# A change to a kernel

A Trainium2 kernel in Tile for eight cores. Each change is traced through the code before it is run; then its result is given, and at the end why.

## The inputs

From the reference program:

~~~python
D_MODEL = 1024
BATCH = 1
SEQ = 256
DEPTH = 2
D_PLE = 256
D_POOL = 512
D_CONV = D_MODEL - D_POOL
POOL_WINDOWS = (2, 4, 8, 16)
N_POOL_GROUPS = len(POOL_WINDOWS)
POOL_GROUP_DIM = D_POOL // N_POOL_GROUPS
CONV_WIDTH = 31
D_IN_PROJ = D_POOL + 2 * D_CONV
D_FF_DENSE = 2816
N_EXPERTS = 8
TOP_K = 2
D_FF_EXPERT = 3584
N_DENSE = (DEPTH + 1) // 2
N_MOE = DEPTH // 2
DEEPNORM_ALPHA = (2.0 * DEPTH) ** 0.25
DEEPNORM_BETA = (8.0 * DEPTH) ** -0.25
LN_EPS = 1e-5
kernel_name = "hybrid_pool_conformer_moe_deepnorm"
_drawn_inputs = setup_float32
def setup_float32(seed: int = 0) -> dict:
    key = jax.random.key(0)
    ks = iter(jax.random.split(key, 32))
    f32 = jnp.float32
    def nrm(shape, scale):
        return jax.random.normal(next(ks), shape, f32) * scale
    def gain(shape):
        return 1.0 + nrm(shape, 0.02)
    L = DEPTH
    return {
        "x": nrm((BATCH, SEQ, D_MODEL), 1.0),
        "p": nrm((DEPTH, BATCH, SEQ, D_PLE), 1.0),
        "w_in": nrm((L, D_MODEL, D_IN_PROJ), D_MODEL ** -0.5),
        "pool_w": nrm((L, N_POOL_GROUPS, POOL_GROUP_DIM, POOL_GROUP_DIM), POOL_GROUP_DIM ** -0.5),
        "pool_scale": gain((L, D_POOL)),
        "conv_w": nrm((L, CONV_WIDTH, D_CONV), CONV_WIDTH ** -0.5),
        "conv_b": nrm((L, D_CONV), 0.02),
        "conv_ln_g": gain((L, D_CONV)),
        "conv_ln_b": nrm((L, D_CONV), 0.02),
        "conv_pw": nrm((L, D_CONV, D_CONV), D_CONV ** -0.5),
        "w_out": nrm((L, D_MODEL, D_MODEL), DEEPNORM_BETA * D_MODEL ** -0.5),
        "ln1_g": gain((L, D_MODEL)),
        "ln1_b": nrm((L, D_MODEL), 0.02),
        "dense_w1": nrm((N_DENSE, D_MODEL, D_FF_DENSE), D_MODEL ** -0.5),
        "dense_w3": nrm((N_DENSE, D_MODEL, D_FF_DENSE), D_MODEL ** -0.5),
        "dense_w2": nrm((N_DENSE, D_FF_DENSE, D_MODEL), DEEPNORM_BETA * D_FF_DENSE ** -0.5),
        "router_w": nrm((N_MOE, D_MODEL, N_EXPERTS), D_MODEL ** -0.5),
        "exp_w1": nrm((N_MOE, N_EXPERTS, D_MODEL, D_FF_EXPERT), D_MODEL ** -0.5),
        "exp_w3": nrm((N_MOE, N_EXPERTS, D_MODEL, D_FF_EXPERT), D_MODEL ** -0.5),
        "exp_w2": nrm((N_MOE, N_EXPERTS, D_FF_EXPERT, D_MODEL), DEEPNORM_BETA * D_FF_EXPERT ** -0.5),
        "ln2_g": gain((L, D_MODEL)),
        "ln2_b": nrm((L, D_MODEL), 0.02),
        "ple_gate_w": nrm((L, D_MODEL, D_MODEL), D_MODEL ** -0.5),
        "ple_w": nrm((L, D_PLE, D_MODEL), DEEPNORM_BETA * D_PLE ** -0.5),
    }
def setup_float32(seed=0):
    import zlib
    import numpy as np
    out = dict(_drawn_inputs(seed))
    spreads = {}
    factors = {'pool_scale': 7.327, 'conv_b': 5.899, 'conv_ln_g': 7.109, 'conv_ln_b': 8.0}
    for name, (base, spread) in spreads.items():
        noise = np.random.default_rng([zlib.crc32(name.encode()), seed]).standard_normal(out[name].shape)
        drawn = base * np.exp(spread * noise) if base else spread * noise
        out[name] = __import__('jax').numpy.asarray(drawn.astype(out[name].dtype))
    for name, factor in factors.items():
        out[name] = (out[name] * factor).astype(out[name].dtype)
    return out
def setup_inputs():
    return {k: jnp.asarray(v).astype(jnp.bfloat16) for k, v in setup_float32(0).items()}
~~~

## The kernel

This version passes the check below. Parts that the changes do not touch are left out, as marked.

~~~python
import numpy as np
import ml_dtypes
from concourse import mybir
import concourse.bass as bass
ACT = mybir.ActivationFunctionType
OP = mybir.AluOpType
BF = mybir.dt.bfloat16
F32 = mybir.dt.float32
F32R = mybir.dt.float32r
AX = mybir.AxisListType
ALPHA = 4.0 ** 0.25
EPS = 1e-5
G = [list(range(8))]
def input_shard_spec():
    c = ("core_a", "core_b", "hbm")
    return {
        "pool_w": (None, ("core_a", "core_b"), None, "hbm"),
        "pool_scale": (None, c),
        "conv_w": (None, None, c),
        "conv_b": (None, c),
        "dense_w1": (None, None, c),
        "dense_w3": (None, None, c),
# ... lines 23 to 43 left out
def kernel(tc, ins, outs):
# ... lines 45 to 47 left out
    band_d = nc.inline_tensor(band_np, name="c_band")
    pid = nc.sync.partition_id()
    pidv = nc.vector.partition_id()
    chain = []
    gates = []
    DEPTH = 5
    SY = mybir.DependencyInfo(mybir.DependencyClass.Sync, mybir.DependencyReason.DATA)
    def load(out, in_):
        d = nc.sync.dma_start(out=out, in_=in_)
        chain.append(d)
        return d
    def wload(out, in_):
        d = nc.sync.dma_start(out=out, in_=in_)
        if len(chain) >= DEPTH:
            tc.add_manual_dep(d.ins, chain[-DEPTH].ins.name, SY, reason="pace")
        while gates:
            tc.add_manual_dep(d.ins, gates.pop().ins.name, SY, reason="gate")
        chain.append(d)
        return d
    from contextlib import ExitStack
    with ExitStack() as es:
# ... lines 69 to 74 left out
        pp = es.enter_context(tc.psum_pool(name="ps", bufs=4))
# ... lines 76 to 80 left out
        x_nat = xp.tile([128, 2, 1024], BF, name="x_nat", tag="X")
        xv = ins["x"][0].rearrange("(b p) c -> p b c", p=128)
        misc = cp.tile([128, 520], BF, name="misc")
# ... lines 84 to 91 left out
        def load_vg(i, f, halves=(0, 1)):
            if 0 in halves:
                win[i] = wp.tile([128, 8, 128], BF, name="win_vg", tag="win_vg")
            src = ins["w_in"][i].rearrange("(k p) c -> p k c", p=128)
            for q in halves:
                f(win[i][:, :, 64 * q : 64 * q + 64], src[:, :, bass.ds(pid * 64 + 512 * (q + 1), 64)])
        def load_wpl(i, f):
            src = ins["w_in"][i].rearrange("(k p) c -> p k c", p=128)
            wpl = wp.tile([128, 8, 128], BF, name="win_p", tag="win_p")
            f(wpl[:], src[:, :, bass.ds((pid // 2) * 128, 128)])
            winp[i] = wpl
        load_vg(0, load)
        load_wpl(0, load)
        cw = cp.tile([31, 2, 64], BF, name="cw")
        nc.scalar.dma_start(out=cw[:], in_=ins["conv_w"].rearrange("i k c -> k i c"))
        band = cp.tile([128, 2, 256], BF, name="band")
        load(band[:], band_d[bass.ds(pid // 2, 1), :, :, :].rearrange("o p b t -> p (o b) t"))
        GBO = cp.tile([2, 2, 128], BF, name="GBO")
        for q, n in enumerate(("ln2_g", "ln2_b")):
            nc.sync.dma_start(out=GBO[q : q + 1], in_=ins[n][:, bass.ds(pid * 128, 128)].unsqueeze(0))
        vecB = cp.tile([36, 128], BF, name="vecB")
        nc.gpsimd.memset(vecB[:], 0.0)
# ... lines 114 to 117 left out
        vecA = cp.tile([64, 128], BF, name="vecA")
        for j, n in enumerate(("ln1_g", "ln1_b", "ln2_g", "ln2_b")):
            nc.gpsimd.dma_start(out=vecA[16 * j : 16 * j + 16, :], in_=ins[n].rearrange("i (k c) -> (i k) c", c=128))
        p_nat = cp.tile([128, 2, 2, 256], BF, name="p_nat")
        nc.gpsimd.dma_start(out=p_nat[:], in_=ins["p"][:, 0].rearrange("i (b t) c -> t i b c", t=128))
        rw8 = cp.tile([8, 128, 8], BF, name="rw8")
        nc.gpsimd.dma_start(out=rw8[:], in_=ins["router_w"][0].rearrange("(k p) e -> k p e", p=128))
        plw, WM, WC = [None] * 2, [None] * 2, [None] * 2
        def load_mix(i, rest=True):
            t = a2.tile([128, 64], BF, name="plw", tag="plw")
            wload(t[:], ins["pool_w"][i, 0])
            plw[i] = t
            t = wp.tile([128, 8, 1024], BF, name="WM", tag="WM")
            srcw = ins["w_out"][i, 0:512].rearrange("(r p) c -> p r c", p=64)
            for h in range(2):
                wload(t[0:64, 4 * h : 4 * h + 4], srcw[:, 4 * h : 4 * h + 4])
            WM[i] = t
            if rest:
                load_cpw(i)
            WC[i] = wp.tile([128, 4, 1024], BF, name="WC", tag="WC")
        def load_cpw(i):
            wload(WM[i][64:128, :, 0:512], ins["conv_pw"][i].rearrange("(r p) c -> p r c", p=64))
        def load_wc(i, h):
            srcw = ins["w_out"][i, 512:1024].rearrange("(k p) c -> p k c", p=128)
            wload(WC[i][:, 2 * h : 2 * h + 2], srcw[:, 2 * h : 2 * h + 2])
        load_mix(0)
        DN = wp.tile([128, 8704], BF, name="DN", tag="DN")
# ... lines 145 to 147 left out
        def load_dense():
            wload(dw1, ins["dense_w1"][0].rearrange("(k p) c -> p k c", p=128))
            wload(dw3, ins["dense_w3"][0].rearrange("(k p) c -> p k c", p=128))
        def load_dw2a():
            wload(dw2[:, 0:2, :], ins["dense_w2"][0, 0:256].rearrange("(k p) c -> p k c", p=128))
        def load_dw2b():
            wload(dw2[0:96, 2, :], ins["dense_w2"][0, 256:352])
        ple_w = [None] * 2
        def load_ple(i):
            g = wp.tile([128, 8, 128], BF, name="gw", tag="gw")
            w = wp.tile([128, 2, 128], BF, name="pw", tag="pw")
            wload(g[:], ins["ple_gate_w"][i].rearrange("(k p) c -> p k c", p=128)[:, :, bass.ds(pid * 128, 128)])
            wload(w[:], ins["ple_w"][i].rearrange("(k p) c -> p k c", p=128)[:, :, bass.ds(pid * 128, 128)])
            ple_w[i] = g, w
        ew = []
        pieces = [(c, j, q) for c in range(14) for j in range(3) for q in range(2)]
        def load_pieces(n):
            for _ in range(int(2 * n)):
                c, j, q = pieces.pop(0)
                if j == 0 and q == 0:
                    ew.append((
                        ep.tile([128, 8, 256], BF, name="ew1", tag="ew1"),
                        ep.tile([128, 8, 256], BF, name="ew3", tag="ew3"),
                        ep.tile([128, 2, 1024], BF, name="ew2", tag="ew2"),
                    ))
                t = ew[c][j]
                if j < 2:
                    src = ins[("exp_w1", "exp_w3")[j]][0, 0, :, c * 256 : (c + 1) * 256].rearrange("(k p) f -> p k f", p=128)
                    wload(t[:, 4 * q : 4 * q + 4], src[:, 4 * q : 4 * q + 4])
                else:
                    r = c * 256 + q * 128
                    wload(t[:, q], ins["exp_w2"][0, 0, r : r + 128, :])
        onesb = cp.tile([128, 128], BF, name="onesb")
        nc.vector.memset(onesb[:], 1.0)
        ones512 = cp.tile([128, 128], BF, name="ones512")
        nc.vector.memset(ones512[:], 1.0 / 512)
        ones1024 = cp.tile([128, 128], BF, name="ones1024")
        nc.vector.memset(ones1024[:], 1.0 / 1024)
        po = [[acc_p.tile([128, 512], F32, name=f"po{jb}{q}") for q in range(2)] for jb in range(2)]
        def warm(n, rhs=None):
            for _ in range(n):
                if rhs is None:
                    nc.tensor.matmul(
                        po[0][0][:].rearrange("p (a f) -> p a f", a=4), onesb[:], onesb[:].unsqueeze(1).to_broadcast([128, 4, 128]),
                        start=True, stop=True,
                    )
                else:
                    nc.tensor.matmul(
                        po[0][0][:].rearrange("p (a f) -> p a f", a=2), onesb[:], rhs.unsqueeze(1).to_broadcast([128, 2, 256]),
                        start=True, stop=True,
                    )
        warm(6)
        sls = []
        for q in range(3):
            t = cp.tile([128, 256], F32, name=f"esl{q}")
            nc.gpsimd.memset(t[:], 0.0)
            sls.append(t)
        I2 = cp.tile([128, 64], BF, name="I2")
        nc.vector.tensor_add(I2[:], ident[:, 0:64], ident[:, 64:128])
        wT = cp.tile([128, 2, 16], BF, name="wT")
        nc.vector.memset(wT[:], 0.0)
        D = []
        def build_D(i, eng):
            d = cp.tile([128, 16, 64], BF, name=f"D{i}")
            eng.tensor_tensor(
                d[:],
                I2[:].unsqueeze(1).to_broadcast([128, 16, 64]),
                wT[:, i, :].unsqueeze(2).to_broadcast([128, 16, 64]),
                OP.mult,
            )
            D.append(d)
        X = xp.tile([128, 8, 256], BF, name="X0", tag="X")
        for q in range(4):
            pt = pp.tile([128, 2, 256], BF, name="pt", tag="mm")
# ... lines 222 to 225 left out
            if q % 2 == 0:
                nc.vector.tensor_copy(X[:, 2 * q : 2 * q + 2, :], pt[:])
            else:
                nc.scalar.copy(X[:, 2 * q : 2 * q + 2, :], pt[:])
        pt = pp.tile([64, 2, 32], BF, name="ptc", tag="mm")
# ... lines 231 to 235 left out
        VA = cp.tile([128, 64], F32, name="VA")
        VB = cp.tile([128, 36], F32, name="VB")
        VAb = cp.tile([128, 64], BF, name="VAb")
        m01 = cp.tile([128, 2], F32, name="m01")
        pT = []
        rwf = cp.tile([128, 8, 8], F32, name="rwf")
        RW = cp.tile([1, 3, 11], F32, name="RW")
        def params_b():
            pt = pp.tile([128, 36], BF, name="ptv", tag="mm")
            nc.tensor.transpose(pt[:], vecB[:], ident[0:36, 0:36])
            nc.vector.tensor_copy(VB[:], pt[:])
        def params_a():
            pt = pp.tile([128, 64], BF, name="ptv", tag="mm")
            nc.tensor.transpose(pt[:], vecA[:], ident[0:64, 0:64])
            nc.vector.tensor_copy(VA[:], pt[:])
            nc.vector.tensor_copy(VAb[:], pt[:])
            nc.vector.tensor_copy(m01[:], ident[:, 0:2])
            params_p()
            own_tokens(X, xf0)
            load_wc(0, 0)
            load_wc(0, 1)
            load_dense()
            load_dw2b()
        def params_p():
            build_D(1, nc.gpsimd)
            for i in range(2):
                pt = pp.tile([128, 2, 256], BF, name="ptp", tag="mm")
                for k in range(2):
                    for b in range(2):
                        nc.tensor.transpose(pt[:, k, b * 128 : (b + 1) * 128], p_nat[:, i, b, k * 128 : (k + 1) * 128], ident)
                t = cp.tile([128, 2, 256], BF, name=f"pT{i}")
                nc.vector.tensor_scalar(t[:], pt[:], 0.5, None, OP.mult)
                pT.append(t)
        def params_r():
            pt = pp.tile([128, 8, 8], BF, name="ptr", tag="mm")
            for e in range(8):
                nc.tensor.transpose(pt[:, e, :], rw8[:, :, e], ident[0:8, 0:8])
            nc.vector.tensor_copy(rwf[:].rearrange("p k e -> p e k"), pt[:])
            for q in range(2):
                nc.vector.memset(po[1][q][:], 0.0)
        cgbs = []
        def params_c():
            cgb = pp.tile([1, 2, 8], F32, name="cgb", tag="mm")
            for q in range(2):
                for k in range(8):
                    c = 8 + 16 * q + k
                    nc.tensor.matmul(cgb[:, q, :], VA[:, c : c + 1], rwf[:, k, :], start=(q == 0 and k == 0), stop=(q == 1 and k == 7), skip_group_check=True)
            cgbs.append(cgb)
        def params_d():
            cgb = cgbs[0]
            nc.vector.memset(RW[:], 0.0)
            for q in range(3):
                nc.vector.memset(RW[:, q, 8 + q : 9 + q], 1.0)
            nc.vector.tensor_copy(RW[:, 0:2, 0:8], cgb[:])
            nc.vector.tensor_mul(rwf[:], rwf[:], VA[:, 8:16].unsqueeze(2).to_broadcast([128, 8, 8]))
        def coll(out, in_, **kw):
            with tc.collective(replica_groups=G, shared_outs=[out], sems=1) as cc:
                (recv,) = cc.sems
                inc = cc.remote_dma_broadcast_einops(out, in_, remote_sem=recv, **kw)
                cc.wait_inc(recv, inc, acquire=[out])
        def coll_tok(out, in_):
            with tc.collective(replica_groups=G, shared_outs=[out], sems=1) as cc:
                (recv,) = cc.sems
                inc = 0
                for b in range(2):
                    inc += cc.remote_dma_broadcast_einops(
                        out[:, b], in_[16 * b : 16 * b + 16], remote_sem=recv, repeat="R j f -> S (R j) f"
                    )
                cc.wait_inc(recv, inc, acquire=[out])
        def own_tokens(X, dst):
            v = X[:].rearrange("p k (b r j) -> p k b r j", b=2, r=8)
            dv = dst[:].rearrange("p k (b j) -> p k b j", b=2)
            for b in range(2):
                nc.vector.tensor_copy(dv[:, :, b, :], v[:, :, b, bass.ds(pidv, 1), :].rearrange("p k o j -> p k (o j)"))
        def ln_tail(sl, z, T, g, b, outs_):
            n_ = sl.stop - sl.start
            bt = lambda a: a.unsqueeze(1).to_broadcast([n_, 8, 32])
            bc = lambda a: a.unsqueeze(2).to_broadcast([n_, 8, 32])
            mm = ap.tile([128, 32], F32, name="mm", tag="mm")[sl]
            nc.vector.tensor_copy(mm, T[:, 0, :])
            ve = ap.tile([128, 32], F32, name="ve", tag="ve")[sl]
# ... lines 317 to 319 left out
            sd = ap.tile([128, 32], F32, name="sd", tag="sd")[sl]
            nc.scalar.activation(sd, ve, ACT.Sqrt)
            nc.scalar.preload_act_table(ACT.Silu)
            nz = ap.tile([128, 8, 32], F32, name="nz", tag="nz")[sl]
            nc.vector.tensor_sub(nz, z, bt(mm))
            nc.vector.tensor_mul(nz, nz, bc(g))
            rs = ap.tile([128, 32], F32, name="rs", tag="rs")[sl]
            nc.vector.reciprocal(rs, sd)
            nc.vector.tensor_mul(nz, nz, bt(rs))
            return [nc.vector.tensor_add(o, nz, bc(b)) for o in outs_][0]
        bt = lambda a: a.unsqueeze(1).to_broadcast([128, 8, 32])
        bc = lambda a: a.unsqueeze(2).to_broadcast([128, 8, 32])
        def resid_z(xf, pm, jn, i):
            c0 = jn * 32 + i * 8
            zb = ap.tile([128, 8, 32], BF, name="zb", tag="zb")
            nc.vector.scalar_tensor_tensor(zb[:], xf, ALPHA, pm, OP.mult, OP.add)
            sq = ap.tile([128, 8, 32], BF, name="sq", tag="sq")
            nc.scalar.activation(sq[:], zb[:], ACT.Square)
            z = ap.tile([128, 8, 32], F32, name="z", tag="z")
            nc.vector.scalar_tensor_tensor(z[:], xf, ALPHA, pm, OP.mult, OP.add)
            zg = a2.tile([128, 8, 32], BF, name="zgb", tag="xb")
            zi = nc.vector.tensor_mul(zg[:], z[:], bc(VA[:, c0 : c0 + 8]))
            T = pp.tile([128, 2, 32], F32, name="T", tag="mm")
            for r in range(8):
# ... lines 344 to 346 left out
            ST = a2.tile([128, 48], F32, name="ST", tag="ST")
            nm = ap.tile([128, 32], F32, name="nm", tag="mm")
            nc.vector.tensor_scalar(nm[:], T[:, 0, :], -1.0, None, OP.mult)
            ve = ap.tile([128, 32], F32, name="ve", tag="ve")
            nc.vector.tensor_mul(ve[:], nm[:], nm[:])
            nc.vector.scalar_tensor_tensor(ve[:], T[:, 1, :], EPS, ve[:], OP.add, OP.subtract)
            nc.vector.tensor_scalar(ve[:], ve[:], EPS, None, OP.max)
            sd = ap.tile([128, 32], F32, name="sd", tag="sd")
            nc.scalar.activation(sd[:], ve[:], ACT.Sqrt)
            nc.scalar.preload_act_table(ACT.Silu)
            cb0 = ap.tile([128, 32], F32, name="cb0", tag="cb0")
            nc.vector.tensor_scalar(cb0[:], nm[:], m01[:, 0:1], None, OP.mult)
            nc.vector.reciprocal(ST[:, 0:32], sd[:])
            si = nc.vector.scalar_tensor_tensor(ST[:, 32:48].bitcast(BF), sd[:], m01[:, 1:2], cb0[:], OP.mult, OP.add)
            return z, zg, ST, nm, zi, si
        def coll2(o1, i1, o2, i2):
            with tc.collective(replica_groups=G, shared_outs=[o1, o2], sems=2) as cc:
                s1, s2 = cc.sems
                n1 = cc.remote_dma_broadcast_einops(o1, i1, remote_sem=s1, repeat="R p f -> S p R f")
                n2 = cc.remote_dma_broadcast_einops(o2, i2, remote_sem=s2, repeat="R p f -> S p R f")
                cc.wait_inc(s1, n1, acquire=[o1])
                cc.wait_inc(s2, n2, acquire=[o2])
        def send_z(zg, ST, name):
            Z = xp.tile([128, 8, 8, 32], BF, name=name, tag="X")
            S = ap.tile([128, 8, 48], F32, name="STr", tag="STr")
            coll2(Z[:].rearrange("p r k t -> p r (k t)"), zg[:].rearrange("p k t -> p (k t)"), S[:], ST[:])
            return Z, S
        def gb_rows(dst, w, c0, n):
            pr_ = pp.tile([2, n], F32, name="gbr", tag="mm")
            for k in range(8):
                nc.tensor.matmul(pr_[:], VAb[:, c0 + k : c0 + k + 17 : 16], w[:, k, :], start=(k == 0), stop=(k == 7))
            nc.vector.tensor_copy(dst, pr_[:])
        def mixer(i, xk, n4, xo, post, post2):
            pvg = pp.tile([128, 256], F32, name="pvg", tag="mm")
            for k in range(8):
                nc.tensor.matmul(n4(pvg[:]), win[i][:, k, :], xk(k), start=(k == 0), stop=(k == 7))
            sg = ap.tile([64, 256], F32, name="sg", tag="sg")
            nc.scalar.activation(sg[:], pvg[64:128, :], ACT.Tanh, scale=0.5)
            V2 = ap.tile([128, 288], BF, name="V2", tag="V2")
# ... lines 386 to 390 left out
            pu = pp.tile([128, 256], F32, name="pu", tag="mm")
            for k in range(8):
                nc.tensor.matmul(n4(pu[:]), winp[i][:, k, :], xk(k), start=(k == 0), stop=(k == 7))
            u = ap.tile([128, 256], BF, name="u", tag="u")
            nc.scalar.copy(u[:], pu[:])
            py = pp.tile([64, 256], F32, name="py", tag="mm")
            for k in range(8):
                nc.tensor.matmul(py[:], D[i][:, k, :], V2[:, 2 * k : 2 * k + 256], start=(k == 0), stop=False)
            post()
            pd = pp.tile([128, 2, 64], F32, name="pd", tag="mm")
            for b in range(2):
                nc.tensor.matmul(pd[:, b, :], u[:, b * 128 : (b + 1) * 128], plw[i][:], start=(b == 0), stop=(b == 1), skip_group_check=True)
            for k in range(8, 16):
                nc.tensor.matmul(py[:], D[i][:, k, :], V2[:, 2 * k : 2 * k + 256], start=False, stop=(k == 15))
            d = ap.tile([128, 2, 64], BF, name="d", tag="d")
            nc.vector.tensor_copy(d[:], pd[:])
            ym = ap.tile([128, 8, 32], BF, name="ym", tag="ym")
            perm = lambda a: a.rearrange("p s (b j) -> p b s j", b=2)
            nat = lambda a: a.rearrange("p (b s j) -> p b s j", b=2, s=8)
            nc.scalar.activation(perm(ym[64:128]), nat(py[:]), ACT.Identity, bias=VB[0:64, 32 + i : 33 + i])
            nc.scalar.preload_act_table(ACT.Sqrt)
            ppo = pp.tile([64, 256], F32, name="ppo", tag="mm")
            for b in range(2):
                nc.tensor.matmul(ppo[:], d[:, b, :], band[:, b, :], start=(b == 0), stop=(b == 1))
            gates.append(nc.vector.tensor_scalar(perm(ym[0:64]), nat(ppo[:]), VB[0:64, 34 + i : 35 + i], None, OP.mult))
            YA = a2.tile([128, 8, 32], BF, name="YA", tag="YA")
            coll(YA[:], ym[:], rearrange="R p S t -> S p R t")
            post2()
            warm(4, ym[:].rearrange("p s t -> p (s t)"))
            yc = YA[64:128]
            sq = ap.tile([128, 8, 32], BF, name="sqc", tag="sq")
            nc.scalar.activation(sq[64:128], yc, ACT.Square)
            T = pp.tile([128, 2, 32], F32, name="Tc", tag="mm")
            for r in range(8):
                nc.tensor.matmul(T[:, 0, :], ones512[64:128], YA[64:128, r, :], start=(r == 0), stop=False, skip_group_check=True)
            for r in range(8):
                nc.tensor.matmul(T[:, 1, :], ones512[64:128], sq[64:128, r, :], start=False, stop=(r == 7), skip_group_check=True)
            pm = pp.tile([128, 8, 32], F32, name="pm", tag="mm")
            for m in range(8):
                for r in range(8):
                    nc.tensor.matmul(
                        pm[:, m, :], WM[i][0:64, r, m * 128 : (m + 1) * 128], YA[0:64, r, :],
                        start=(m == 0 and r == 0), stop=False, skip_group_check=True,
                    )
            warm(8)
            sn = ap.tile([128, 8, 32], F32, name="sn", tag="sn")
            ln_tail(slice(64, 128), yc, T[64:128], VB[64:128, i * 8 : i * 8 + 8], VB[64:128, 16 + i * 8 : 24 + i * 8], [sn[64:128]])
            s = ap.tile([128, 8, 32], BF, name="s", tag="s")
            nc.scalar.activation(s[64:128], sn[64:128], ACT.Silu)
            nc.scalar.preload_act_table(ACT.Sqrt)
            pc = pp.tile([128, 4, 32], F32, name="pc", tag="mm")
            for m in range(4):
                for r in range(8):
# ... lines 444 to 447 left out
            yv = ap.tile([128, 4, 32], BF, name="yv", tag="yv")
            nc.vector.tensor_copy(yv[:], pc[:])
            for m in range(8):
                for k in range(4):
# ... lines 452 to 454 left out
                    )
            warm(2)
            return pm
        def reduce_scatter(pf_bf, mid):
            rc = xp.tile([128, 8, 256], BF, name="rc", tag="X")
            nc.scalar.preload_act_table(ACT.Sqrt)
            coll(rc[:], pf_bf[:], rearrange="R p S t -> S p R t")
            mid()
            warm(4, pf_bf[:, 0])
            ps = pp.tile([128, 256], F32, name="rs_ps", tag="mm")
            for r in range(8):
                nc.tensor.matmul(ps[:], ident, rc[:, r, :], start=(r == 0), stop=(r == 7))
            return ps[:].rearrange("p (m t) -> p m t", m=8)
        xf0 = ap.tile([128, 8, 32], F32, name="xo", tag="xo")
# ... lines 469 to 478 left out
        load_wc(1, 1)
        load_pieces(0.5)
        X1, S1 = send_z(zg1, ST1, "X1")
        x1 = ap.tile([128, 8, 32], F32, name="xn", tag="xn")
        nc.vector.tensor_add(x1[:], z1[:], bt(nm1[:]))
        nc.vector.tensor_mul(x1[:], x1[:], bc(VA[:, 0:8]))
        nc.vector.tensor_mul(x1[:], x1[:], bt(ST1[:, 0:32]))
        nc.vector.tensor_add(x1[:], x1[:], bc(VA[:, 16:24]))
        pqs = []
        wg2 = cp.tile([2, 2, 128], BF, name="wg2")
        def ple_pre(i):
            pq = pp.tile([128, 256], F32, name="pq", tag="mm")
            for k in range(2):
                nc.tensor.matmul(pq[:], ple_w[i][1][:, k, :], pT[i][:, k, :], start=(k == 0), stop=(k == 1))
            t = ap.tile([128, 256], F32, name="pqs", tag="pqs")
            nc.vector.tensor_copy(t[:], pq[:])
            pqs.append(t)
            gb_rows(wg2[:, i, :], ple_w[i][0], 32 + i * 8, 128)
        MM = (128, 128, 96)
        rowc = pp.tile([128, 6, 2], F32, name="rowc", tag="mm")
        def rows(j):
            for m in range(3):
                for k in range(8):
                    nc.tensor.matmul(
                        rowc[0 : MM[m], 2 * m + j, :], (dw1, dw3)[j][:, k, m * 128 : m * 128 + MM[m]], VAb[:, k : k + 17 : 16],
                        start=(j == 0 and m == 0 and k == 0), stop=(j == 1 and m == 2 and k == 7), skip_group_check=True,
                    )
        rows(0)
        warm(4)
        rowb = cp.tile([128, 6, 2], BF, name="rowb")
        wr = cp.tile([2, 6, 128], BF, name="wr")
        h = ap.tile([128, 3, 256], BF, name="h", tag="hd")
        r8 = lambda a: a.rearrange("p (r t) -> p r t", r=8)
        h13s = []
        def d_up(m, mid=None):
            mm = MM[m]
            h13 = pp.tile([128, 2, 256], F32, name="h13", tag="mm")
            for j, w in enumerate((dw1, dw3)):
                for k in range(8):
                    nc.tensor.matmul(
                        r8(h13[0:mm, j, :]), w[:, k, m * 128 : m * 128 + mm], X1[:, :, k, :],
                        start=(j == 0 and k == 0), stop=False, skip_group_check=True,
                    )
                if j == 0 and mid:
                    mid()
            h13s.append(h13)
        def d_fix(m):
# ... lines 526 to 532 left out
            a1 = ap.tile([128, 256], F32, name="a1", tag=("P", "Pg")[m % 2])
            nc.vector.tensor_mul(r8(a1[0:mm]), r8(h13s[m][0:mm, 0, :]), rsx)
            sl = a2.tile([128, 256], F32, name="sl", tag="sl")
            nc.scalar.activation(sl[0:mm], a1[0:mm], ACT.Silu)
            a3 = ap.tile([128, 256], F32, name="a3", tag=("Sm", "t2")[m % 2])
            nc.vector.tensor_mul(r8(a3[0:mm]), r8(h13s[m][0:mm, 1, :]), rsx)
            return sl, a3
        def d_h(m, sl, a3):
            nc.vector.tensor_mul(h[0 : MM[m], m, :], sl[0 : MM[m]], a3[0 : MM[m]])
# ... lines 542 to 546 left out
        ptw = pp.tile([2, 6, 128], BF, name="ptw", tag="mm")
        def row_t():
            for q in range(6):
                nc.tensor.transpose(ptw[:, q, 0 : MM[q // 2]], rowb[0 : MM[q // 2], q, :], ident[0 : MM[q // 2], 0 : MM[q // 2]])
            nc.scalar.copy(wr[:, 0:2, :], ptw[:, 0:2, :])
            nc.vector.tensor_copy(wr[:, 2:4, :], ptw[:, 2:4, :])
            nc.scalar.copy(wr[:, 4:6, 0:96], ptw[:, 4:6, 0:96])
# ... lines 554 to 560 left out
        d_h(2, *f2)
        def evac_pf(pf, pa, c2):
            o = pf[:].rearrange("p s (m t) -> p m s t", m=8)[:, 2 * c2 : 2 * c2 + 2]
            src = pa[:].rearrange("p j (s t) -> p j s t", s=8)
            if c2 % 2 == 0:
                return nc.vector.tensor_copy(o, src)
            return nc.scalar.copy(o, src)
        pf = xp.tile([128, 8, 256], BF, name="pf", tag="X")
        pas = []
        def d_down(c2, ms):
            if 0 in ms:
                pas.append(pp.tile([128, 2, 256], F32, name="pa", tag="mm"))
            for j in range(2):
                c = c2 * 2 + j
                for m in ms:
                    nc.tensor.matmul(
                        pas[c2][:, j, :], dw2[0 : MM[m], m, c * 128 : (c + 1) * 128], h[0 : MM[m], m, :],
                        start=(j == 0 and m == 0), stop=(m == 2), skip_group_check=True,
                    )
        for c2 in range(3):
            d_down(c2, (0, 1))
        for c2 in range(3):
            d_down(c2, (2,))
            evac_pf(pf, pas[c2], c2)
        d_down(3, (0, 1, 2))
        last = evac_pf(pf, pas[3], 3)
        gates.append(last)
        load_cpw(1)
        load_pieces(0.5)
        OD = wp.tile([128, 8704], BF, name="OD", tag="DN")
        O = [OD[:, 0:1024], OD[:, 1024:2048]]
        nc.gpsimd.memset(O[1], 0.0)
        NB = 8
        def ple(i, zg, ST, fill, fill2):
            Y2, S2 = send_z(zg, ST, "Y2")
            warm(6)
            Y2v = Y2[:].rearrange("p r k (b j) -> p k b r j", b=2)
            S2v = S2[:, :, 0:32].rearrange("p r (b j) -> p b r j", b=2)
            S2c = S2[0:2, :, 32:48].bitcast(BF).rearrange("p r (b j) -> p b r j", b=2)
            pg = pp.tile([128, 2, 256], F32, name="pg", tag="mm")
            for k in range(8):
                nc.tensor.matmul(n4(pg[:, 0, :]), ple_w[i][0][:, k, :], Y2v[:, k], start=(k == 0), stop=False, skip_group_check=True)
            warm(1)
            nc.tensor.matmul(n4(pg[:, 0, :]), wg2[:, i, :], S2c, start=False, stop=False, skip_group_check=True)
            nc.tensor.matmul(n4(pg[:, 1, :]), GBO[:, i, :], S2c, start=False, stop=True, skip_group_check=True)
            zo = ap.tile([128, 256], F32, name="zo", tag="sn")
            for b in range(2):
                nc.vector.tensor_copy(
                    n4(zo[:])[:, b], Y2v[:, bass.ds(pidv, 1), b].rearrange("p o r j -> p (o r) j")
                )
            ga_ = ap.tile([128, 256], F32, name="ga_", tag="tg1")
            nc.vector.tensor_mul(n4(ga_[:]), n4(pg[:, 0, :]), S2v)
            tg = ap.tile([128, 256], F32, name="tg", tag="nz")
            nc.scalar.activation(tg[:], ga_[:], ACT.Tanh, scale=0.5)
            nc.vector.tensor_add(zo[:], pg[:, 1, :], zo[:])
            nc.vector.tensor_mul(n4(zo[:]), n4(zo[:]), S2v)
            t2 = ap.tile([128, 256], F32, name="t2", tag="t2")
            nc.vector.scalar_tensor_tensor(t2[:], tg[:], 1.0, pqs[i][:], OP.add, OP.mult)
            y3b = ap.tile([128, 256], BF, name="y3b", tag="x3b")
            fill()
            warm(4)
            gates.append(nc.vector.tensor_add(y3b[:], zo[:], t2[:]))
            fill2()
            return y3b
        n4 = lambda a: a.rearrange("p (b r j) -> p b r j", b=2, r=8)
        ps = reduce_scatter(pf, lambda: ple_pre(0))
        _, zg2, ST2, _, zi, si = resid_z(x1[:], ps, 1, 0)
        gates.append(zi)
        load_vg(1, wload, (1,))
        gates.append(si)
        load_pieces(2)
        x3b = ple(0, zg2, ST2, params_c, params_d)
        X3 = xp.tile([128, 8, 256], BF, name="X3", tag="X")
        coll(X3[:], x3b[:], repeat="R p f -> S p R f")
        load_pieces(4.5)
        warm(7, x3b[:])
        x3 = ap.tile([128, 8, 32], F32, name="x3", tag="xo")
        gb1 = p_nat[:].rearrange("p i b c -> p (i b c)")
        def fill1():
            own_tokens(X3, x3)
            for q, n in enumerate(("ln1_g", "ln1_b")):
                nc.sync.dma_start(out=gb1[q : q + 1, :], in_=ins[n][1:2, :])
            load_pieces(6)
        pm = mixer(1, lambda k: X3[:, k, :], lambda a: a, x3, lambda: None, fill1)
        z = ap.tile([128, 8, 32], F32, name="z", tag="z")
        zb = ap.tile([128, 8, 32], BF, name="zb", tag="zb")
        nc.vector.scalar_tensor_tensor(zb[:], x3[:], ALPHA, pm[:], OP.mult, OP.add)
        sq = ap.tile([128, 8, 32], BF, name="sq", tag="sq")
        nc.scalar.activation(sq[:], zb[:], ACT.Square)
        nc.vector.scalar_tensor_tensor(z[:], x3[:], ALPHA, pm[:], OP.mult, OP.add)
        zg = a2.tile([128, 8, 32], BF, name="zgb", tag="xb")
        nc.vector.tensor_mul(zg[:], z[:], bc(VA[:, 8:16]))
        T = pp.tile([128, 2, 32], F32, name="T", tag="mm")
        for r in range(8):
            nc.tensor.matmul(T[:, 0, :], ones1024[:], zb[:, r, :], start=(r == 0), stop=False, skip_group_check=True)
        for r in range(8):
            nc.tensor.matmul(T[:, 1, :], ones1024[:], sq[:, r, :], start=False, stop=(r == 7), skip_group_check=True)
        yt = ap.tile([32, 8, 128], BF, name="yt", tag="yt")
        ptys = []
        for hh_ in range(2):
            pty = pp.tile([32, 4, 128], BF, name="pty", tag="mm")
            for k in range(4):
                nc.tensor.transpose(pty[:, k, :], zg[:, 4 * hh_ + k, :], ident)
            ptys.append(pty)
        nc.scalar.copy(yt[:, 0:4], ptys[0][:])
        pl = pp.tile([32, 11], F32, name="pl", tag="mm")
        for k in range(8):
            nc.tensor.matmul(pl[:, 0:8], z[:, k, :], rwf[:, k, :], start=(k == 0), stop=False, skip_group_check=True)
        nm = ap.tile([128, 32], F32, name="nm", tag="mm")
        nc.vector.tensor_scalar(nm[:], T[:, 0, :], -1.0, None, OP.mult)
        ve = ap.tile([128, 32], F32, name="ve", tag="ve")
        nc.vector.tensor_mul(ve[:], nm[:], nm[:])
        nc.vector.scalar_tensor_tensor(ve[:], T[:, 1, :], EPS, ve[:], OP.add, OP.subtract)
        nc.vector.tensor_scalar(ve[:], ve[:], EPS, None, OP.max)
        sd = ap.tile([128, 32], F32, name="sd", tag="sd")
# ... lines 676 to 678 left out
        rs = ap.tile([128, 32], F32, name="rs", tag="rs")
        nc.vector.reciprocal(rs[:], sd[:])
        for q, t in enumerate((nm, sd, rs)):
            nc.tensor.matmul(pl[:], t[0:1, :], RW[:, q, :], start=False, stop=(q == 2), skip_group_check=True)
        L = ap.tile([32, 11], F32, name="L", tag="L")
        nc.vector.tensor_copy(L[:], pl[:])
        m8 = ap.tile([32, 8], F32, name="m8", tag="m8")
        i8 = ap.tile([32, 8], mybir.dt.uint32, name="i8", tag="i8")
        nc.vector.max(m8[:], L[:, 0:8])
        dm = ap.tile([32, 1], F32, name="dm", tag="dm")
        nc.vector.tensor_scalar(dm[:], m8[:, 0:1], m8[:, 1:2], L[:, 10:11], OP.subtract, OP.mult)
        nc.vector.max_index(i8[:], m8[:], L[:, 0:8])
        i8f = ap.tile([32, 8], F32, name="i8f", tag="i8f")
        nc.vector.tensor_copy(i8f[:], i8[:])
        th = ap.tile([32, 1], F32, name="th", tag="th")
        nc.scalar.activation(th[:], dm[:], ACT.Tanh, scale=0.5)
        ga = ap.tile([32, 11], F32, name="ga", tag="ga")
        nc.vector.tensor_copy(ga[:, 8:11], L[:, 8:11])
        w12 = ap.tile([32, 2], F32, name="w12", tag="w12")
        gb = ap.tile([32, 8], F32, name="gb", tag="gb")
        nc.vector.tensor_scalar(w12[:, 0:1], th[:], 0.5, 0.5, OP.mult, OP.add)
        nc.vector.tensor_scalar(w12[:, 1:2], th[:], -0.5, 0.5, OP.mult, OP.add)
        nc.vector.tensor_scalar(ga[:, 0:8], iota8[0:32], i8f[:, 0:1], w12[:, 0:1], OP.is_equal, OP.mult)
        nc.vector.tensor_scalar(gb[:], iota8[0:32], i8f[:, 1:2], w12[:, 1:2], OP.is_equal, OP.mult)
        gi = nc.vector.tensor_add(ga[:, 0:8], ga[:, 0:8], gb[:])
        gates.append(cpy)
        load_pieces(0.5)
        gates.append(gi)
        load_pieces(10)
        load_ple(1)
        GA = ap.tile([128, 2, 11], F32, name="GA", tag="GA")
        XT = xp.tile([128, 2, 1024], BF, name="XT", tag="X")
        ytf = yt[:].rearrange("p k c -> p (k c)")
        with tc.collective(replica_groups=G, shared_outs=[XT[:], GA[:]], sems=2) as cc:
            sx, sg = cc.sems
            ix = ig = 0
            for b in range(2):
                ix += cc.remote_dma_broadcast_einops(XT[:, b], ytf[16 * b : 16 * b + 16], remote_sem=sx, repeat="R j f -> S (R j) f")
            for b in range(2):
                ig += cc.remote_dma_broadcast_einops(GA[:, b], ga[16 * b : 16 * b + 16], remote_sem=sg, repeat="R j f -> S (R j) f")
            cc.wait_inc(sg, ig, acquire=[GA[:]])
            cc.wait_inc(sx, ix, acquire=[XT[:]])
        nsb = ap.tile([128, 2, 128], BF, name="nsb", tag="sq")
        nc.vector.memset(nsb[:], 0.0)
        y1 = ap.tile([128, 8, 32], F32, name="xn", tag="xn")
        nc.vector.tensor_add(y1[:], z[:], bt(nm[:]))
        nc.vector.tensor_mul(y1[:], y1[:], bc(VA[:, 8:16]))
        nc.vector.tensor_mul(y1[:], y1[:], bt(rs[:]))
        nc.vector.tensor_add(y1[:], y1[:], bc(VA[:, 24:32]))
        warm(4)
        hps = []
        for q in range(3):
            t = pp.tile([128, 2, 256], F32, name="eh13", tag="mm")
            nc.scalar.activation(t[:, 1, :], iota, ACT.Copy, scale=0.0)
            hps.append(t)
        gap_ = GA[:, :, bass.ds(pidv, 1)].rearrange("p b o -> p (b o)")
        mkb = ap.tile([128, 2], BF, name="mkb", tag="mkb")
        nc.vector.tensor_scalar(mkb[:], gap_, 0.0, None, OP.is_gt)
        gate = ap.tile([128, 2], F32, name="gate", tag="gate")
        nc.vector.tensor_copy(gate[:], gap_)
        nc.vector.tensor_copy(nsb[:, :, 0:2], GA[:, :, 8:10])
        pr = pp.tile([128, 4], F32, name="pr", tag="mm")
        nc.tensor.matmul(pr[:, 2:3], onesb[:], mkb[:, 0:1], start=True, stop=False, skip_group_check=True)
        nc.tensor.matmul(pr[:, 2:3], onesb[:], mkb[:, 1:2], start=False, stop=False, skip_group_check=True)
        nc.tensor.matmul(pr[:, 0:1], tri, mkb[:, 0:1], start=False, stop=False, skip_group_check=True)
        nc.tensor.matmul(pr[:, 1:2], onesb[:], mkb[:, 0:1], start=False, stop=False, skip_group_check=True)
        nc.tensor.matmul(pr[:, 1:2], tri, mkb[:, 1:2], start=False, stop=True, skip_group_check=True)
        cnt = ap.tile([1, 2], mybir.dt.int32, name="cnt", tag="cnt")
        nc.vector.tensor_scalar(cnt[:, 0:1], pr[0:1, 2:3], 1.0, None, OP.max)
        nc.vector.tensor_scalar(cnt[:, 1:2], pr[0:1, 2:3], 128.0, 511.0, OP.is_gt, OP.mult)
        rk = ap.tile([128, 2], F32, name="rk", tag="rk")
        nc.vector.scalar_tensor_tensor(rk[:], mkb[:], -256.0, pr[:, 0:2], OP.mult, OP.add)
        P = ap.tile([128, 2, 256], BF, name="P", tag="P")
        Pg = ap.tile([128, 2, 256], BF, name="Pg", tag="Pg")
# ... lines 753 to 756 left out
        for en, eng in engs.items():
# ... lines 758 to 760 left out
            if en == "pe":
                eng.move_shape([r0], [[(1, rn)]])
            else:
                r1 = eng.shape_register(1)
                eng.move_shape([r0, r1], [[(1, rn)], [(1, rn), (256, 2)]])
                dyn[en].append(r1)
        def more_regs(en):
            eng = engs[en]
            rb = eng.value_load(cnt[0:1, 1:2], min_val=0, max_val=511)
            r = eng.shape_register(2)
            if en == "pe":
                r2 = eng.shape_register(1)
                eng.move_shape([r2, r], [[(1, rb + 1)], [(1, (rb + 1) // 2 + 1 - (rb + 1) // 512)]])
                dyn[en] += [r2, r]
            else:
                eng.move_shape([r], [[(1, rb + 1)]])
                dyn[en].append(r)
        dy = lambda a, en, j=0: a.shape_from_register(dyn[en][j])
        for b in range(2):
            nc.gpsimd.tensor_scalar(Pg[:, b, :], iota, rk[:, b : b + 1], gate[:, b : b + 1], OP.is_equal, OP.mult)
        XG = xp.tile([128, 8, 256], BF, name="XG", tag="X")
        R = pp.tile([128, 256], F32, name="R", tag="mm")
        for b in range(2):
            nc.tensor.matmul(dy(R[:], "pe"), nsb[:, b, :], dy(P[:, b, :], "pe"), start=(b == 0), stop=(b == 1))
        Rb = ap.tile([128, 256], BF, name="Rb", tag="zb")
        nc.vector.tensor_copy(dy(Rb[:], "dve"), dy(R[:], "dve"))
        pas = []
        def gat(kp):
            if kp < 2:
                pa = po[0][kp][:].rearrange("p (j t) -> p j t", j=2)
            else:
                pa = pp.tile([128, 2, 256], F32, name="pxg", tag="mm")[:]
            for j in range(2):
                k = kp * 2 + j
                for b in range(2):
                    nc.tensor.matmul(
                        dy(pa[:, j, :], "pe"), XT[:, b, k * 128 : (k + 1) * 128], dy(P[:, b, :], "pe"),
                        start=(j == 0 and b == 0), stop=False, skip_group_check=True,
                    )
            pas.append(pa)
        def gat2(kp):
            pa = pas[kp]
            for j in range(2):
                k = kp * 2 + j
                nc.tensor.matmul(dy(pa[:, j, :], "pe"), gb1[:, k * 128 : (k + 1) * 128], dy(Rb[:], "pe"), start=False, stop=True, skip_group_check=True)
            if kp % 2 == 1:
                nc.vector.tensor_copy(dy(XG[:, 2 * kp : 2 * kp + 2, :], "dve", 1), dy(pa, "dve", 1))
            else:
                nc.scalar.activation(dy(XG[:, 2 * kp : 2 * kp + 2, :], "act", 1), dy(pa, "act", 1), ACT.Copy)
        gat(0)
        gat(1)
        gat2(0)
        gat2(1)
        for kp in (2, 3):
            gat(kp)
            gat2(kp)
        NF = 28
        def up(f):
            a, b3, _ = ew[f // 2]
            h13 = hps[f % 3]
            ff = f % 2
            for j, w in enumerate((a, b3)):
                for k in range(8):
                    nc.tensor.matmul(dy(h13[:, j, :], "pe"), w[:, k, ff * 128 : (ff + 1) * 128], dy(XG[:, k, :], "pe"), start=(k == 0), stop=(k == 7))
            sl = sls[f % 3]
            nc.scalar.activation(dy(sl[:], "act"), dy(h13[:, 0, :], "act"), ACT.Silu)
            hh = a2.tile([128, 256], BF, name="ehh", tag="ehh")
            nc.vector.tensor_mul(hh[:], sl[:], h13[:, 1, :])
            return hh
        def down(f, hh):
            e2 = ew[f // 2][2]
            ff = f % 2
            for q in range(2):
                nc.tensor.matmul(
                    po[0][q][:], hh[:, 0:128], e2[:, ff, q * 512 : (q + 1) * 512],
                    start=(f == 0), stop=(f == NF - 1), skip_group_check=True,
                )
            for q in range(2):
                nc.tensor.matmul(
                    dy(po[1][q][:], "pe", 1), hh[:, 128:256], dy(e2[:, ff, q * 512 : (q + 1) * 512], "pe", 1),
                    start=(f == 0), stop=(f == NF - 1), skip_group_check=True,
                )
        prev = None
        for f in range(NF):
            hh = up(f)
            if f == 0:
                for en in engs:
                    more_regs(en)
            if prev is not None:
                down(f - 1, prev)
                if f % 2 == 0 and (f - 1) // 2 + NB < 14:
                    load_pieces(3)
            prev = hh
            if f == 3:
                ptS = pp.tile([128, 2, 256], BF, name="ptS", tag="mm")
                for jb in range(2):
                    for b in range(2):
                        nc.tensor.transpose(ptS[:, jb, b * 128 : (b + 1) * 128], Pg[:, b, jb * 128 : (jb + 1) * 128], ident)
                Sm = ap.tile([128, 2, 256], BF, name="Sm", tag="Sm")
                for jb in range(2):
                    nc.scalar.copy(
                        Sm[:, jb].rearrange("p (s b j) -> p b s j", s=8, b=2), ptS[:, jb].rearrange("p (b s j) -> p b s j", s=8, b=2)
                    )
        down(NF - 1, prev)
        nc.vector.tensor_copy(O[0][:, 0:512], po[0][0][:])
        nc.scalar.copy(O[0][:, 512:1024], po[0][1][:])
        nc.vector.tensor_copy(dy(O[1][:, 0:512], "dve", 2), dy(po[1][0][:], "dve", 2))
        nc.scalar.activation(dy(O[1][:, 512:1024], "act", 2), dy(po[1][1][:], "act", 2), ACT.Copy)
        pf = xp.tile([128, 8, 256], BF, name="pf2", tag="X")
        for c2 in range(4):
            pa = pp.tile([128, 2, 256], F32, name="pa2", tag="mm")
            for j in range(2):
                c = c2 * 2 + j
                nc.tensor.matmul(pa[:, j, :], O[0][:, c * 128 : (c + 1) * 128], Sm[:, 0, :], start=True, stop=False)
                nc.tensor.matmul(dy(pa[:, j, :], "pe", 2), O[1][:, c * 128 : (c + 1) * 128], dy(Sm[:, 1, :], "pe", 2), start=False, stop=True)
            evac_pf(pf, pa, c2)
        ps = reduce_scatter(pf, lambda: ple_pre(1))
        _, zg4, ST4, _, _, _ = resid_z(y1[:], ps, 1, 1)
        y3b = ple(1, zg4, ST4, lambda: None, lambda: None)
        ot = ap.tile([128, 2, 128], BF, name="ot", tag="yt")
        for b in range(2):
            pt = pp.tile([128, 128], BF, name="ptf", tag="mm")
            nc.tensor.transpose(pt[:], y3b[:, b * 128 : (b + 1) * 128], ident)
            (nc.vector.tensor_copy, nc.scalar.copy)[b](ot[:, b, :], pt[:])
        OUTt = xp.tile([128, 2, 8, 128], BF, name="OUT", tag="X")
        coll(OUTt[:], ot[:], repeat="R p b f -> S p b R f")
        OUT = OUTt[:].rearrange("p b r f -> p b (r f)")
        ov = outs[0][0].rearrange("(b p) c -> p b c", p=128)
        nc.sync.dma_start(out=ov[:, 0, :], in_=OUT[:, 0])
        nc.scalar.dma_start(out=ov[:, 1, :], in_=OUT[:, 1])
~~~

## The check

Each version is built for the chip and then run in the instruction-level simulator with its race detector on. The run must end, and the outputs must be finite and agree with the reference within bounds. A version can fail by a data race, a semaphore race, a deadlock, NaN or inf, wrong values, a read of memory that it has not written, or a refusal by the build. The simulator fills memory that was never written with NaN and refuses most reads of bytes that still belong to an earlier tile. Tile gives a tile its slot at its first write; tiles of one tag take their slots in the order in which the code first writes them, while other ready work may be reordered; a deadlock over slots is found when the kernel is built.

## Change 1, to the kernel above

~~~diff
--- before.py
+++ after.py
@@ -416,7 +416,7 @@
             YA = a2.tile([128, 8, 32], BF, name="YA", tag="YA")
             coll(YA[:], ym[:], rearrange="R p S t -> S p R t")
             post2()
-            warm(4, ym[:].rearrange("p s t -> p (s t)"))
+            warm(4 if i == 0 else 7, ym[:].rearrange("p s t -> p (s t)"))
             yc = YA[64:128]
             sq = ap.tile([128, 8, 32], BF, name="sqc", tag="sq")
             nc.scalar.activation(sq[64:128], yc, ACT.Square)
@@ -600,7 +600,6 @@
             pg = pp.tile([128, 2, 256], F32, name="pg", tag="mm")
             for k in range(8):
                 nc.tensor.matmul(n4(pg[:, 0, :]), ple_w[i][0][:, k, :], Y2v[:, k], start=(k == 0), stop=False, skip_group_check=True)
-            warm(1)
             nc.tensor.matmul(n4(pg[:, 0, :]), wg2[:, i, :], S2c, start=False, stop=False, skip_group_check=True)
             nc.tensor.matmul(n4(pg[:, 1, :]), GBO[:, i, :], S2c, start=False, stop=True, skip_group_check=True)
             zo = ap.tile([128, 256], F32, name="zo", tag="sn")
@@ -632,7 +631,7 @@
         x3b = ple(0, zg2, ST2, params_c, params_d)
         X3 = xp.tile([128, 8, 256], BF, name="X3", tag="X")
         coll(X3[:], x3b[:], repeat="R p f -> S p R f")
-        load_pieces(4.5)
+        load_pieces(4)
         warm(7, x3b[:])
         x3 = ap.tile([128, 8, 32], F32, name="x3", tag="xo")
         gb1 = p_nat[:].rearrange("p i b c -> p (i b c)")
@@ -640,7 +639,7 @@
             own_tokens(X3, x3)
             for q, n in enumerate(("ln1_g", "ln1_b")):
                 nc.sync.dma_start(out=gb1[q : q + 1, :], in_=ins[n][1:2, :])
-            load_pieces(6)
+            load_pieces(6.5)
         pm = mixer(1, lambda k: X3[:, k, :], lambda a: a, x3, lambda: None, fill1)
         z = ap.tile([128, 8, 32], F32, name="z", tag="z")
         zb = ap.tile([128, 8, 32], BF, name="zb", tag="zb")
@@ -720,11 +719,6 @@
             cc.wait_inc(sx, ix, acquire=[XT[:]])
         nsb = ap.tile([128, 2, 128], BF, name="nsb", tag="sq")
         nc.vector.memset(nsb[:], 0.0)
-        y1 = ap.tile([128, 8, 32], F32, name="xn", tag="xn")
-        nc.vector.tensor_add(y1[:], z[:], bt(nm[:]))
-        nc.vector.tensor_mul(y1[:], y1[:], bc(VA[:, 8:16]))
-        nc.vector.tensor_mul(y1[:], y1[:], bt(rs[:]))
-        nc.vector.tensor_add(y1[:], y1[:], bc(VA[:, 24:32]))
         warm(4)
         hps = []
         for q in range(3):
@@ -786,10 +780,7 @@
         nc.vector.tensor_copy(dy(Rb[:], "dve"), dy(R[:], "dve"))
         pas = []
         def gat(kp):
-            if kp < 2:
-                pa = po[0][kp][:].rearrange("p (j t) -> p j t", j=2)
-            else:
-                pa = pp.tile([128, 2, 256], F32, name="pxg", tag="mm")[:]
+            pa = po[kp // 2][kp % 2][:].rearrange("p (j t) -> p j t", j=2)
             for j in range(2):
                 k = kp * 2 + j
                 for b in range(2):
@@ -807,12 +798,9 @@
                 nc.vector.tensor_copy(dy(XG[:, 2 * kp : 2 * kp + 2, :], "dve", 1), dy(pa, "dve", 1))
             else:
                 nc.scalar.activation(dy(XG[:, 2 * kp : 2 * kp + 2, :], "act", 1), dy(pa, "act", 1), ACT.Copy)
-        gat(0)
-        gat(1)
-        gat2(0)
-        gat2(1)
-        for kp in (2, 3):
+        for kp in range(4):
             gat(kp)
+        for kp in range(4):
             gat2(kp)
         NF = 28
         def up(f):
@@ -846,6 +834,12 @@
             if f == 0:
                 for en in engs:
                     more_regs(en)
+            if f == 4:
+                y1 = ap.tile([128, 8, 32], F32, name="xn", tag="xn")
+                nc.vector.tensor_add(y1[:], z[:], bt(nm[:]))
+                nc.vector.tensor_mul(y1[:], y1[:], bc(VA[:, 8:16]))
+                nc.vector.tensor_mul(y1[:], y1[:], bt(rs[:]))
+                nc.vector.tensor_add(y1[:], y1[:], bc(VA[:, 24:32]))
             if prev is not None:
                 down(f - 1, prev)
                 if f % 2 == 0 and (f - 1) // 2 + NB < 14:
@@ -883,8 +877,13 @@
             nc.tensor.transpose(pt[:], y3b[:, b * 128 : (b + 1) * 128], ident)
             (nc.vector.tensor_copy, nc.scalar.copy)[b](ot[:, b, :], pt[:])
         OUTt = xp.tile([128, 2, 8, 128], BF, name="OUT", tag="X")
-        coll(OUTt[:], ot[:], repeat="R p b f -> S p b R f")
-        OUT = OUTt[:].rearrange("p b r f -> p b (r f)")
+        with tc.collective(replica_groups=G, shared_outs=[OUTt[:, 0], OUTt[:, 1]], sems=2) as cc:
+            incs = [
+                cc.remote_dma_broadcast_einops(OUTt[:, b], ot[:, b], remote_sem=cc.sems[b], repeat="R p f -> S p R f")
+                for b in range(2)
+            ]
+            for b in range(2):
+                cc.wait_inc(cc.sems[b], incs[b], acquire=[OUTt[:, b]])
         ov = outs[0][0].rearrange("(b p) c -> p b c", p=128)
-        nc.sync.dma_start(out=ov[:, 0, :], in_=OUT[:, 0])
-        nc.scalar.dma_start(out=ov[:, 1, :], in_=OUT[:, 1])
+        for b in range(2):
+            (nc.sync, nc.scalar)[b].dma_start(out=ov[:, b, :], in_=OUTt[:, b].rearrange("p r f -> p (r f)"))
~~~

### Trace

1. The diff, in order.
 - `warm(4 if i == 0 else 7, ...)`: three more throwaway matmuls into `po[0][0]` in mixer 1.
 - `warm(1)` in `ple` goes: one throwaway write to `po[0][0]` fewer, in both calls.
 - `load_pieces(4.5)` becomes 4, and 6 becomes 6.5 in `fill1`: one half-piece moves; tags `ew1/ew3/ew2`, lists `chain` and `gates`.
 - `y1` (tag `xn`) moves from before `hps` to `f == 4`; it reads `z`, `nm`, `rs` and `VA`.
 - `gat` uses `po[kp // 2][kp % 2]` for all kp, so `po[1][0]` and `po[1][1]` replace the two `pxg` tiles of tag `mm`.
 - All four `gat` calls come before all four `gat2` calls.
 - The last collective is split into two broadcasts, two semaphores and two acquired halves of `OUTt`; the output DMAs read the halves.

2. Warm matmuls. `warm` with a `rhs` writes `po[0][0]` as [128, 2, 256] with `start=True, stop=True`. In mixer 1 the next user of that bank's contents is `gat(0)`, whose first matmul has `start=(j == 0 and b == 0)`. Could seven instead of four leave something behind? The bits are cleared by that start, so the gather overwrites the columns it writes: the Trainium skill's PSUM page says `first_mm` clears the bits of the whole bank on the written quadrants. In `ple` the removed `warm(1)` sat between matmuls into `pg`, another bank, and nothing waits on its result. Only PE filler time changes.

3. Pieces, counted in halves. The printed calls before the expert loop are 0.5, 0.5, 2, 4.5, 6, 0.5 and 10, which make 24 pieces, or 48 halves, or 8 chunks at 6 halves each. After the change they are 0.5, 0.5, 2, 4, 6.5, 0.5 and 10: 24 again, with `int(8.0)` = 8 and `int(13.0)` = 13 in the altered calls. In the loop, f = 2 gives 0 + 8 < 14, f = 12 gives 5 + 8 = 13 < 14, and f = 14 gives 14, which stops: six chunks, for 14 in all. `pieces.pop(0)` never meets an empty list.

4. Does the moved half-piece create a wait cycle? The gate appended by `gates.append(nc.vector.tensor_add(y3b[:], ...))` is taken by the first of the 8 halves. The gate from `ppo` in mixer 1 is appended before `coll(YA...)` and `post2()`, so the first of the 13 halves in `fill1` takes it. The moved half now waits for that `tensor_scalar`. That instruction reads `ppo`, which needs `d` and `band`, with `X3` further upstream; none of them needs an expert piece. The two `gb1` DMAs precede the 13 halves on the sync queue, and the 8 halves before them wait only for the `y3b` gate and pacing on earlier loads. No expert tile is recycled among the first eight chunks. No edge points back.

5. `y1` moved to `f == 4`. Are `z`, `nm` and `rs` still those tiles there, under the same names? Between the old and new places the printed code binds, among others, `t`, `hps`, `gap_`, `mkb`, `gate`, `pr`, `cnt`, `rk`, `P`, `Pg`, `R`, `Rb`, `pas`, `XG`, `prev`, `hh`, `ptS` and `Sm`. `z`, `nm` and `rs` are not rebound. The left-out lines around `engs` cannot be read and are not guessed at.
 Tags: `z` is tag `z`, `nm` tag `mm` of `ap`, `rs` tag `rs`. Tiles of `ap` and `a2` written in between carry `sq`, `mkb`, `gate`, `cnt`, `rk`, `P`, `Pg`, `zb`, `Sm` and the `a2` tag `ehh`. The next tile of tag `z` or `ap` tag `mm` is in `resid_z(y1[:], ps, 1, 1)`, which comes after `y1`. So no later tile asks for those slots while they are held.

6. The slot of `y1` itself: tag `xn` last held `x1`, whose printed last read is `resid_z(x1[:], ps, 1, 0)`, long before. Outside its own vector instructions, the first read of `y1` is the last `resid_z`, after the loop; f runs 0 to 27, so f = 4 is met and the name exists. The five vector instructions use [128, 8, 32] operands in SBUF, as before. They stand between `up(4)`'s vector multiply into `hh` and `down(3)`; they share no tile with either. They cost DVE time, nothing else.

7. `gat` into `po`. Indices: kp 0 → `po[0][0]`, 1 → `po[0][1]`, 2 → `po[1][0]`, 3 → `po[1][1]`. Each is [128, 512] F32, 2048 bytes per partition, one bank, and `rearrange("p (j t) -> p j t", j=2)` gives [128, 2, 256].
 Bits in one bank: j=0, b=0 starts and writes `rn` columns from 0; j=0, b=1 accumulates; j=1, b=0 has no start, finds bits clear at columns 256 and up, and overwrites; j=1, b=1 accumulates. `gat2` then adds both halves. Does deferring all `gat2` calls until four groups are open let one start clear another's bits? The four groups are in four different banks, and the zero region is one bank, so no.

8. Who else has those banks? `po[1][q]` was zeroed in `params_r` by `nc.vector.memset(po[1][q][:], 0.0)`. Question: did the passing kernel need those zeros later, now that gathered data overwrites them? The next writer is `down(0)`: `dy(po[1][q][:], "pe", 1)` with `start=(f == 0)`. Its width is `rb + 1`, 1 or 512, since `cnt[:, 1:2]` is 0 or 511.
 With rb = 0, column 0 is overwritten at f = 0, accumulated for f = 1 to 27, and columns 1 to 511 keep gather leftovers.
 The final reads are `dy(po[1][0][:], "dve", 2)` and `dy(po[1][1][:], "act", 2)`, whose registers come from `move_shape([r], [[(1, rb + 1)]])`: 1 column too. Leftovers are never read; `O[1]` keeps the zeros of its gpsimd memset elsewhere.
 With rb = 511 all 512 columns are overwritten at f = 0. Zeros were not relied on.

9. Hazards between the gather and `down(0)`. `gat2(2)` reads `po[1][0]` on ScalarE and `gat2(3)` reads `po[1][1]` on VectorE. `down(0)` is issued after `up(1)`, and `up(0)` already needs all eight k slices of `XG`, which those two copies write. `down(0)` also takes `hh` from `up(0)`. The reads therefore finish before the PE overwrites those banks. Different engines read different banks while the PE writes others, so no bank is shared at once; within a bank Tile orders the matmuls before the copy.

10. Slots of PSUM tag `mm`, four buffers. Held from before: three `hps`; `pr`, then `R`, pass through the fourth. `ptS` at f = 3 needs one: `R` is released by the copy to `Rb`. Previously the two `pxg` tiles also passed through that slot; demand falls. `R`'s copy waits on no gather, so no slot cycle appears. In `gat2`, `Rb` is written before the first read, by `nc.vector.tensor_copy(dy(Rb[:], "dve"), ...)`, in the same width `rn` the PE register uses.

11. The split collective. `OUTt` is [128, 2, 8, 128]; `OUTt[:, b]` is [128, 8, 128] and `ot[:, b]` [128, 128], under `repeat="R p f -> S p R f"`, the same shape relation as `X3` with `x3b`. `coll2` already opens two shared outputs with two semaphores.
 Could one half's wait be satisfied by the other's data? Broadcast b increments `cc.sems[b]` only, and `wait_inc(cc.sems[b], incs[b], acquire=[OUTt[:, b]])` waits for its own full count. Half 0 covers bytes 0 to 2047 of each partition and half 1 bytes 2048 to 4095, so the acquires do not overlap. That differs from one semaphore shared by two in-flight transfers, which the skill's DMA page warns about.

12. Output DMAs. `OUTt[:, b].rearrange("p r f -> p (r f)")` merges contiguous 256-byte rows into [128, 1024], matching `ov[:, b, :]`. Half 0 goes out on sync and half 1 on scalar, each after its own acquire. `ot[:, 0]` comes from VectorE and `ot[:, 1]` from ScalarE, each read by its own broadcast. Every byte of the output has exactly one writer.

13. Weighing. No printed line yields a fault. The riskiest new access is the gather into `po[1]` over zeros that looked required; it is closed by `start=(f == 0)` in `down` together with the final reads being limited to `rb + 1` columns. Residual doubt lies in `shared_outs` naming two slices of one tile. The forecast is that the version should pass.

Verdict before the run: it passes the check (chance of passing: 88 in 100).

### Result

The version passed the check.

## Why change 1 passed

A near version read memory that it had not written, or went out of bounds:

~~~text
concourse.bass_interp.WorkerFailure: Worker process crashed during simulation: 1 (exit code 1), 2 (exit code 1), 3 (exit code 1), 4 (exit code 1), 5 (exit code 1), 6 (exit code 1), 7 (exit code 1), 8 (exit code 1)
Worker 1 raised RuntimeError: Attempt to read data for sbuf tensor ew2_1866 (id: 212) accessed memory that's potentially conflicting with
- ew2_1308 (line 171, id: 160)
(The other workers' errors are in this exception's `raised`, and on stderr.)
~~~

From that version to this one:

~~~diff
--- before.py
+++ after.py
@@ -640,5 +640,5 @@
             for q, n in enumerate(("ln1_g", "ln1_b")):
                 nc.sync.dma_start(out=gb1[q : q + 1, :], in_=ins[n][1:2, :])
-            load_pieces(6)
+            load_pieces(6.5)
         pm = mixer(1, lambda k: X3[:, k, :], lambda a: a, x3, lambda: None, fill1)
         z = ap.tile([128, 8, 32], F32, name="z", tag="z")
~~~

The easiest place to break is the bookkeeping of the expert weight halves. `pieces` holds 14 × 3 × 2 = 84, and each `load_pieces(n)` pops `int(2 * n)`. The change takes one half away with `load_pieces(4)` and returns it in `fill1` with `load_pieces(6.5)`. The printed calls before the loop then pop 1 + 1 + 4 + 8 + 13 + 1 + 20 = 48 halves. `load_pieces(3)` runs at f = 2, 4, …, 12, six times, for 36 more: 84 exactly.

The near version differs only in `load_pieces(6)`: 47 + 36 = 83. The half left over is the last of the list, c = 13, j = 2, q = 1, so `wload(t[:, q], ins["exp_w2"]...)` never fills `ew2[:, 1]` of the last chunk. `down(27)` reads `e2[:, ff, ...]` with ff = 1 there. The message fits: a read of `ew2_1866` meets bytes of an earlier tile, `ew2_1308`. These are likely chunk 13 and the chunk that held its slot before; the message does not give the chunk numbers. The other late halves are only delayed: chunk 7's last half arrives at f = 2 and is first read by `down(15)`.

The rule comes from the statement of the check: most reads of bytes still belonging to an earlier tile are refused.

On a chip. No chip run of this version is shown, and a pass in the simulator leaves that open.

The trace in hindsight. Step 3 decided it, with 48 halves before the loop and six chunks in it, "for 14 in all". It tested for an empty list and did not spell out that one half too few would leave the last `ew2` half unwritten.

Step 6 is false in a count: "The five vector instructions" are four, two `tensor_add` and two `tensor_mul`. Step 9 is false where it has two copies write all eight slices of `XG`: `gat2(2)` and `gat2(3)` write slices 4 to 7, and `gat2(0)` and `gat2(1)` write 0 to 3; its order still holds, because `up(0)` needs all four copies. Step 8's "columns 1 to 511 keep gather leftovers" is too broad: `gat` writes only `rn` columns from 0 and from 256, so where `rn` is below 256 the other columns keep the zeros of `params_r`; none of them is read. Step 11 has `wait_inc` itself wait, but it only declares the count; it is the later accesses to the acquired half, here the output DMA's read, that wait for it.

Step 4's "No expert tile is recycled among the first eight chunks" rests on the pool depth of `ep`, which is left out; step 8's register positions rest on the left-out start of `dyn`. The pass settles, for the simulator, the doubt in step 13 about `shared_outs` naming two slices of one tile, and the gather into `po[1]`.

To carry over. When a change moves part of a prefetch between calls that pop from one list, add up every pop, loop trips included, against the length of the list: one too few can leave the last tile partly unwritten, and in a slot that held an earlier tile its reader then meets that tile.
